# A change to a kernel

A Trainium2 kernel in raw Bass. Each change is traced through the code before it is run; then its result is given, and at the end why.

## The inputs

From the reference program:

~~~python
D_MODEL = 1024
BATCH = 1
SEQ = 256
DEPTH = 1
N_MEM = 256
SB_HEADS = 8
SB_HEAD_DIM = 64
SB_WIDTH = SB_HEADS * SB_HEAD_DIM
ML_HEADS = 4
ML_HEAD_DIM = 128
ML_WIDTH = ML_HEADS * ML_HEAD_DIM
ML_CONV = 4
ML_CHUNK = 128
XA_HEADS = 4
XA_HEAD_DIM = 128
XA_WIDTH = XA_HEADS * XA_HEAD_DIM
N_BRANCH = 3
D_FF = 2816
FF_CONV = 3
Q_BLOCK = 128
EPS = 1e-6
IN_SIZES = (SB_WIDTH, SB_WIDTH, SB_WIDTH, ML_WIDTH, ML_WIDTH, ML_WIDTH, ML_WIDTH,
            ML_HEADS, ML_HEADS, XA_WIDTH, N_BRANCH * D_MODEL)
IN_TOTAL = sum(IN_SIZES)
DEPTH_2 = 2
MEM_LEN = 256
HG_HEADS = 8
HG_KDIM = 128
HG_VDIM = 128
HG_QK_W = HG_HEADS * HG_KDIM
HG_WIDTH = HG_HEADS * HG_VDIM
HG_CHUNK = 64
MLA_HEADS = 8
MLA_NOPE = 64
MLA_ROPE = 32
MLA_VDIM = 64
MLA_WIDTH = MLA_HEADS * MLA_VDIM
MLA_Q_RANK = 256
MLA_KV_RANK = 128
ROPE_THETA = 10000.0
MEM_HEADS = 4
MEM_HDIM = 128
MEM_WIDTH = MEM_HEADS * MEM_HDIM
MIX_WIDTH = HG_WIDTH + MLA_WIDTH + MEM_WIDTH
IN_WIDTH = sum(IN_SIZES_2)
RMS_EPS = 1e-6
def setup_inputs(seed=0):
    out = dict(first_inputs(seed))
    for name, value in second_inputs(seed + 1).items():
        if name != "x":
            out[name + "_2"] = value
    return out
def setup_inputs(seed=0):
    import zlib
    import numpy as np
    out = dict(_drawn_inputs(seed))
    spreads = {}
    factors = {'g_mix': 3.499,
     'ml_conv_b': 8.0,
     'ml_b_i': 64.0,
     'ml_g_out': 8.0,
     'g_mem': 8.0,
     'xa_g_q': 8.0,
     'xa_g_k': 8.0,
     'g_ffn': 3.784,
     'ff_conv_b': 7.596,
     'mem_2': 6.149,
     'hgrn_lb_logits_2': 4.042,
     'hgrn_out_norm_2': 8.0,
     'mla_q_norm_2': 8.0,
     'mla_kv_norm_2': 8.0,
     'w_mla_uq_2': 4.52,
     'w_mla_uk_2': 5.019,
     'w_mla_uv_2': 2.892,
     'w_mem_k_2': 6.875,
     'w_mem_v_2': 5.94}
    for name, (base, spread) in spreads.items():
        noise = np.random.default_rng([zlib.crc32(name.encode()), seed]).standard_normal(out[name].shape)
        drawn = base * np.exp(spread * noise) if base else spread * noise
        out[name] = __import__('jax').numpy.asarray(drawn.astype(out[name].dtype))
    for name, factor in factors.items():
        out[name] = (out[name] * factor).astype(out[name].dtype)
    return out
~~~

## The kernel

This version passes the check below. Parts that the changes do not touch are left out, as marked.

~~~python
import contextlib
import math
import numpy as np
import concourse.bass as bass
from concourse import mybir
F32 = mybir.dt.float32
F32R = mybir.dt.float32r
U32 = mybir.dt.uint32
I32 = mybir.dt.int32
ALU = mybir.AluOpType
ACT = mybir.ActivationFunctionType
AX = mybir.AxisListType
P = 128
SEQ, DM = 256, 1024
NB = SEQ // P
# ... lines 16 to 23 left out
FT = D_FF // P
HG_H, HG_D = 8, 128
# ... lines 26 to 28 left out
TRI = P + P + P
HALVES = (64, 32, 16, 8, 4, 2, 1)
SMALL = HALVES[2:]
def constants():
# ... lines 33 to 56 left out
    at, n = {}, 0
    for name, a in parts.items():
        at[name] = (n, n + a.shape[1])
# ... lines 60 to 69 left out
    return np.ascontiguousarray(table), at, np.ascontiguousarray(tree.reshape(P, -1))
# ... lines 71 to 79 left out
def block1_groups(a):
    w = a["w_in"][0]
    o = {}
    at = 0
    for name, n in (("sbq", 512), ("sbk", 512), ("sbv", 512), ("mlq", 512), ("mlk", 512), ("mlv", 512),
                    ("mlo", 512), ("if", 8), ("xaq", 512), ("gate", 3 * DM)):
        o[name] = at
        at += n
# ... lines 88 to 105 left out
def layer_groups(a, L):
    w = a["w_in_2"][L]
    o = {}
    at = 0
    for name, n in (("hgq", DM), ("hgf", DM), ("hgi", DM), ("hgg", DM), ("ckv", Q_RANK + KV_RANK + ROPE),
                    ("mlag", 512), ("memq", 512), ("memg", 512)):
        o[name] = at
        at += n
# ... lines 114 to 123 left out
    at = [name for name, _ in groups].index("hgg0")
    groups[at:] = [("mlaout0", mlaout[0]), ("hgo0", []), ("hgg0", hg["hgg0"]), ("hgo1", []), ("hgg1", hg["hgg1"]), ("hgo2", []),
                   ("mlaout1", mlaout[1])]
# ... lines 127 to 134 left out
class Signals:
    def __init__(self, new):
# ... lines 137 to 229 left out
        self.mla_ptk = new("mla_ptk")
        self.mla_y = new("mla_y")
        self.mla_g = new("mla_g")
        self.mla_yh = new("mla_yh")
        self.mla_yl = new("mla_yl")
        self.hg_l = new("hg_l")
        self.hg_n = new("hg_n")
        self.hg_x = new("hg_x")
        self.hg_u = new("hg_u")
        self.hg_v = new("hg_v")
        self.hg_f = new("hg_f")
        self.hg_lt = new("hg_lt")
        self.hg_lh = new("hg_lh")
        self.hg_ll = new("hg_ll")
        self.hg_d = new("hg_d")
        self.hg_e = new("hg_e")
        self.hg_z = new("hg_z")
# ... lines 247 to 252 stand in the diff
        self.hg_sc = new("hg_sc")
        self.hg_yl = new("hg_yl")
        self.hg_sq = new("hg_sq")
        self.hg_ss = new("hg_ss")
        self.hg_r = new("hg_r")
        self.hg_y = new("hg_y")
        self.hg_yh = new("hg_yh")
        self.ln_v = new("ln_v")
        self.ln_r = new("ln_r")
        self.ln_s = new("ln_s")
        self.eps_ok = new("eps_ok")
        self.merged = new("merged")
STAGES1, STAGES2 = 8, 5
TURN1 = {"mem": (0, 0), "h": (4, 8), "ml": (8, 16), "mem2": (10, 20), "merged": (14, 28), "ffn": (18, 36), "end": (22, 44)}
TURN2 = {"x": (0, 0), "c": (4, 8), "mem2": (6, 11), "end": (10, 19)}
UNITS = 8
def stack_kernel(nc, a, out):
    groups = [((None, name), ps) for name, ps in block1_groups(a)]
    for L in range(LAYERS):
# ... lines 272 to 275 left out
    for key, ps in groups:
# ... lines 277 to 279 left out
        elif key[1] == "memq":
            runs = [((key[0], name), b, b + 2) for b in (0, 2) for name in ("memq", "memg")]
        elif key[1] == "hgi1":
            runs = [(key, 0, 3), ((key[0], "mlaout0"), 0, 2), (key, 3, 4)]
        elif key[1] in ("hgout1", "memg", "mlaout0"):
# ... lines 285 to 295 left out
    with ctx:
# ... lines 297 to 303 left out
        y_hi = sb("y_hi", [P, FT, SEQ], F32R)
        y_lo = sb("y_lo", [P, FT, SEQ], F32R)
# ... lines 306 to 316 left out
        stat = sb("stat", [P, 256])
# ... lines 318 to 322 left out
        mix = ctx.enter_context(nc.psum_tensor("mix", [P, 4, 512], F32))
# ... lines 324 to 330 left out
        def ar(at, *dims):
            v = arena[:, at:at + math.prod(dims)]
# ... lines 333 to 348 left out
            def link(ins):
                count[0] += 1
                ins.then_inc(sem, 1)
                eng.wait_ge(sem, count[0])
# ... lines 353 to 358 left out
        def bank(name, L=None):
            return proj[place[L, name] % 2][:, :, :]
        def tiles(name, L=None):
            return bank(name, L).rearrange("p b (j t) -> p (b j) t", t=SEQ)
        def stage(n, L):
            return s.mixed, n if L is None else STAGES1 + STAGES2 * L + n
# ... lines 365 to 398 left out
        AT, AC = ar(0, HG_H, TRI), ar(3072, 16, 32)
        HZ = [ar(4096 + n * 2048, 4, 2, SEQ) for n in range(2)]
        HQT, HKT, HV, HGT = ar(14336, 8, SEQ), ar(10240, 8, SEQ), ar(12288, NB, DM), ar(8192, 8, SEQ)
        LNG, LNB = ar(12288, DM), ar(13312, DM)
        LF_hi = y_hi[:, 0:8, :].rearrange("p k t -> p (k t)").rearrange("p (b d) -> p b d", b=NB)
        LF_lo = y_lo[:, 0:8, :].rearrange("p k t -> p (k t)").rearrange("p (b d) -> p b d", b=NB)
        C_hi, C_lo = y_hi[:, 8:11, :], y_lo[:, 8:11, :]
        MEM_hi, MEM_lo = y_hi[:, 14:22, :], y_lo[:, 14:22, :]
        STG8, STG44, STG10, STG16 = arena[0:8, 14336:15360], arena[0:44, 15360:15872], arena[0:10, 15872:16000], arena[0:16, 16000:16128]
        TREE_IN = ar(12288, 2048)
        def halves(mul, u, i):
            l = 4 * (u % 2) + i
            half = P if l == 0 else HALVES[l - 1]
            heads = slice(u // 2 * 2, u // 2 * 2 + 2)
            z = HZ[u % 2][:, i, :, :].rearrange("p h t -> p (h t)").rearrange("p (n s x) -> p n s x", s=2, x=half)
            k, q = HKT[:, heads, :], HQT[:, heads, :]
            kq = bass.AP(tensor=k.tensor, offset=k.offset, ap=[k.ap[0], [2 * half, SEQ // half], [q.offset - k.offset + half, 2], [1, half]])
            return mul(z, z, kq, ALU.mult)
        def pair_of(v, p):
            return v[:, 2 * p:2 * p + 2, :]
        def both(v, b_step, n):
            return bass.AP(tensor=v.tensor, offset=v.offset, ap=[v.ap[0], [TRI, 2], [b_step, 2], [1, n]])
        block = ctx.enter_context(nc.Block())
        @block.sync
        def _(sp):
# ... lines 424 to 437 left out
            for c in range(2):
                cols = slice(c * 512, (c + 1) * 512)
                sp.wait_ge(s.ln_x, 4 * LAYERS - 1 + c)
                sp.dma_start(out[0, P:SEQ, cols], X[:, 1, cols]).then_inc(s.out_done, 16)
            sp.wait_ge(s.out_done, 48)
        @block.gpsimd
        def _(pool):
            pool.wait_ge(s.x_in, 16)
            pool.dma_start(TREE_IN[:, :], a["tree"]).then_inc(s.tree_in, 16)
            pool.dma_start(rowbias[:, 0:4], a["ml_b_i"].to_broadcast([P, 4])).then_inc(s.rows_in, 16)
            pool.dma_start(rowbias[:, 4:8], a["ml_b_f"].to_broadcast([P, 4])).then_inc(s.rows_in, 16)
            pool.dma_start(gout[:, :], a["ml_g_out"].rearrange("l h d -> l (h d)").to_broadcast([P, 512])).then_inc(s.rows_in, 16)
            for b in range(NB):
                pool.dma_start(posi[:, b:b + 1], a["positions_2"][0, b * P:(b + 1) * P].rearrange("(p c) -> p c", c=1)).then_inc(s.rows_in, 16)
            mem2 = a["mem_2"][0].rearrange("(b p) d -> p b d", p=P)
            pool.wait_ge(s.ml_s, 1)
            pool.dma_start(MEM2_AT[None], mem2).then_inc(s.mem2_in, 16)
            for L in range(LAYERS):
                if L + 1 < LAYERS:
                    pool.wait_ge(*(stage(8, None) if L == 0 else stage(STAGES2, L - 1)))
# ... lines 458 to 464 stand in the diff
                pool.dma_start(LNB[:, :], a["ln_b_2"][L:L + 1, :].to_broadcast([P, DM])).then_inc(s.ln_in, 16)
# ... lines 466 to 472 stand in the diff
                    pe.wait_ge(evac[g % 2], g // 2)
                o_feature, o_token = tiles(name, L), bank(name, L)
                total = sum(piece_dims(loads)[0] for loads in ps)
                seen = sum(piece_dims(loads)[0] for loads in ps[:begin_at])
                k0 = tile0 + seen
                for n in range(begin_at, end_at):
                    loads = ps[n]
                    slot = at[n] % SPLIT
                    pe.wait_ge(s.w_lo, at[n] + 1)
                    k, cols = piece_dims(loads)
                    if ready is not None:
                        ready(seen + k)
                    wh = whi[slot][:, 0:k * cols].rearrange("p (k c) -> p k c", c=cols)
                    wl = wlo[slot][:, 0:k * cols].rearrange("p (k c) -> p k c", c=cols)
                    last = None
                    if name.rstrip("0123456789") in FEATURE_MAJOR:
                        rows = min(cols, P)
                        for j in range(cols // rows):
                            o = o_feature[0:rows, j, :]
                            for i in range(k):
                                begin, end = seen + i == 0, seen + i == total - 1
                                wc = slice(j * rows, (j + 1) * rows)
                                mm(o, wh[:, i, wc], hi[:, k0 + i, :], start=begin and j % 2 == 0, stop=False, skip_group_check=True)
                                mm(o, wh[:, i, wc], lo[:, k0 + i, :], start=False, stop=False, skip_group_check=True)
                                last = mm(o, wl[:, i, wc], hi[:, k0 + i, :], start=False, stop=end, skip_group_check=True)
                    else:
                        for b in range(NB):
                            o = o_token[:, b, 0:cols]
                            tb = slice(b * P, (b + 1) * P)
                            for i in range(k):
                                begin, end = seen + i == 0, seen + i == total - 1
                                mm(o, hi[:, k0 + i, tb], wh[:, i, :], start=begin, stop=False)
                                mm(o, hi[:, k0 + i, tb], wl[:, i, :], start=False, stop=False)
# ... lines 506 to 511 stand in the diff
            def project_by_block(name, L, hi, lo, begin_at, half):
                ps, at, o_token = shape[L, name], number[L, name], bank(name, L)
                for b in range(NB):
                    tb = slice(b * P, (b + 1) * P)
                    k0 = sum(piece_dims(loads)[0] for loads in ps[:begin_at])
                    for n in range(begin_at, len(ps)):
                        pe.wait_ge(s.w_lo, at[n] + 1)
                        k, cols = piece_dims(ps[n])
                        wh = whi[at[n] % SPLIT][:, 0:k * cols].rearrange("p (k c) -> p k c", c=cols)
                        wl = wlo[at[n] % SPLIT][:, 0:k * cols].rearrange("p (k c) -> p k c", c=cols)
                        o = o_token[:, b, 0:cols]
                        for i in range(k):
                            end = n == len(ps) - 1 and i == k - 1
                            mm(o, hi[:, k0 + i, tb], wh[:, i, :], start=False, stop=False)
                            mm(o, hi[:, k0 + i, tb], wl[:, i, :], start=False, stop=False)
                            last = mm(o, lo[:, k0 + i, tb], wh[:, i, :], start=False, stop=end)
                        if b == NB - 1:
                            last.then_inc(s.w_used, 1)
                        elif n == len(ps) - 1:
                            last.then_inc(half, 1)
                        k0 += k
            def turn(n, src, tile0=0):
                for k in range(tile0, tile0 + n):
                    for b in range(NB):
                        last = nc.tensor.transpose(mix[:, k // 2, (k % 2) * SEQ + b * P:(k % 2) * SEQ + (b + 1) * P], src(k, b), ident)
                    if k % 2 or k == tile0 + n - 1:
# ... lines 538 to 557 left out
            def values(V, W, heads):
                for hh, h in enumerate(heads):
# ... lines 560 to 571 left out
            project("xak", None, MEM_hi, MEM_lo, ready=lambda k: pe.wait_ge(s.mem_lo, k))
# ... lines 573 to 601 left out
            for grp, more in enumerate((("mlq", "mlk"), ("mlv", "mlo"))):
# ... lines 603 to 607 left out
                for hh in range(4):
                    h = 4 * grp + hh
                    rows = slice(64 * (h % 2), 64 * (h % 2) + 64)
# ... lines 611 to 653 left out
            project("out00", None, y_hi, y_lo, 4)
# ... lines 655 to 660 left out
            project("out01", None, y_hi, y_lo, 4)
# ... lines 662 to 677 left out
            for c in range(2):
                project(f"out2{c}", None, y_hi, y_lo, 0)
            for c in range(2):
                project(f"gate1{c}", None, act_hi, act_lo)
            for c in range(2):
                project(f"out1{c}", None, y_hi, y_lo, 8)
# ... lines 684 to 688 left out
            project("o0", None, act_hi, act_lo, ready=lambda k: pe.wait_ge(s.merged_lo, k))
# ... lines 690 to 694 left out
            project("up0", None, act_hi, act_lo, ready=lambda k: pe.wait_ge(s.ffn_lo, k))
            for c in range(1, FT // 2):
                project(f"up{c}", None, act_hi, act_lo)
            project("down0", None, y_hi, y_lo, ready=lambda k: pe.wait_ge(s.ff_l, (k + 1) // 2))
            project("down1", None, y_hi, y_lo, part=(0, 5))
            def layer(L):
# ... lines 701 to 703 left out
                if L == 0:
                    pe.wait_ge(*out_of("down0", None))
                    turn(KT // 2, lambda k, b: X[:, b, k * P:(k + 1) * P], 0)
                    project("down1", None, y_hi, y_lo, part=(5, 11), half=s.tok_half)
                    project("memq", L, act_hi, act_lo, ready=x_ready, part=(0, 2))
# ... lines 709 to 711 left out
                    project("memq", L, act_hi, act_lo, ready=x_ready, part=(2, 4))
                    project("memg", L, act_hi, act_lo, part=(2, 4))
                else:
# ... lines 715 to 717 left out
                    for part in ((0, 2), (2, 4)):
                        project("memq", L, act_hi, act_lo, ready=x_ready, part=part)
# ... lines 720 to 730 left out
                for c in range(2):
                    project(f"memout{c}", L, y_hi, y_lo)
# ... lines 733 to 785 left out
                def turn_logs(half):
                    for b in range(NB):
                        for j in range(4):
                            last = nc.tensor.transpose(mix[:, 2 + b, j * P:(j + 1) * P], HL[:, 4 * half + j, b * P:(b + 1) * P], ident)
# ... lines 790 to 792 left out
                def decays(u, begin, end):
                    pair, four = u // 2, u % 2
                    if u % 4 == 0 and begin == 0:
                        pe.wait_ge(s.hg_ll, 4 * L + (4 if u else 2))
                    for i in range(begin, end):
                        n, h, b = 4 * u + i, 2 * pair + i // 2, i % 2
                        if n >= 2:
                            pe.wait_ge(s.hg_e, 32 * L + n - 1)
                        o = mix[:, n % 2, :]
                        levels = tree[:, b, 4 * four:4 * four + 4, :].rearrange("p l t -> p (l t)")
                        mm(o, LF_hi[:, b, h * P:(h + 1) * P], levels, start=True, stop=False)
                        mm(o, LF_lo[:, b, h * P:(h + 1) * P], levels, start=False, stop=True).then_inc(s.hg_d, 1)
                pe.wait_ge(s.hg_f, L + 1)
                turn_logs(0)
                pe.wait_ge(s.mla_yl, L + 1)
                project("mlaout0", L, y_hi, y_lo, 8, part=(0, 1))
                pe.wait_ge(s.mla_g, 2 * L + 2)
                decays(0, 0, 2)
                turn_logs(1)
                pe.wait_ge(*stage(4, L))
# ... lines 813 to 848 stand in the diff
                    pe.wait_ge(s.hg_at, 4 * L + p + 1)
                    if p % 2 == 0:
                        pe.wait_ge(*out_of(f"hgi{p // 2}", L))
                    if p < 3:
                        g = place[L, f"hgo{p}"]
                        pe.wait_ge(evac[g % 2], g // 2)
                    for hd in range(2):
                        h = 2 * p + hd
                        o = pair_bank(p)[:, 0, hd * SEQ:(hd + 1) * SEQ]
                        mm(o, HV[:, 0, h * P:(h + 1) * P], AT[:, h, 0:SEQ], start=True, stop=False)
                        last = mm(o[:, P:SEQ], HV[:, 1, h * P:(h + 1) * P], AT[:, h, SEQ:TRI], start=False, stop=True)
                    last.then_inc(s.hg_o, 1)
                def squares(p):
                    pe.wait_ge(s.hg_sq, 4 * L + p + 1)
                    mm(pair_bank(p)[:, 1, :], ones, pair_of(HKT, p), start=True, stop=True).then_inc(s.hg_ss, 1)
                def y_ready(k):
# ... lines 865 to 870 stand in the diff
                        gates(4)
                    elif u < 7:
                        gates(u + 1)
                    else:
                        project("mlaout1", L, y_hi, y_lo, 8, part=(0, 1))
                    decays(u, 2, 4)
                    if u == 4:
# ... lines 878 to 893 stand in the diff
                squares(3)
                project("hgout0", L, y_hi, y_lo, ready=y_ready, part=(1, 3))
                project("hgout1", L, y_hi, y_lo, part=(0, 1))
                project("hgout0", L, y_hi, y_lo, ready=y_ready, part=(3, 4))
                if L + 1 < LAYERS:
                    project("hgout1", L, y_hi, y_lo, part=(1, 4), half=s.tok_half)
                else:
                    project_by_block("hgout1", L, y_hi, y_lo, 1, s.tok_half)
                if L + 1 < LAYERS:
                    project("memk", L, MEM_hi, MEM_lo)
            for L in range(LAYERS):
                layer(L)
        @block.scalar
        def _(act):
            fn = nc.scalar.activation
            split = [0]
            def split_until(n):
# ... lines 911 to 938 left out
            def turned(what, L, n, dst, scale, at=0):
                banks, _ = TURN1[what] if L is None else TURN2[what]
                if L is not None:
                    banks += TURN1["end"][0] + TURN2["end"][0] * L
                for k in range(at, at + n):
# ... lines 944 to 957 left out
            def attend_out(i, PB, y0, gated):
                for n in range(2):
# ... lines 960 to 965 left out
                    fn(y_hi[:, y0 + 2 * n:y0 + 2 * n + 2, :], src, ACT.Copy).then_inc(s.at_yh, 1)
# ... lines 967 to 1033 left out
            for grp in range(2):
# ... lines 1035 to 1053 left out
                fn(y_hi[:, 4 + 2 * grp:6 + 2 * grp, :], mix[:, 0, :].rearrange("p (j t) -> p j t", t=SEQ), ACT.Copy).then_inc(s.sb_yh, 1)
# ... lines 1055 to 1061 left out
            def gate(br, c, before=None):
                if before is not None:
# ... lines 1064 to 1079 left out
            turned("ml", None, 4, y_hi[:, 8:12, :], lambda k: 1.0)
# ... lines 1081 to 1104 left out
            def hidden_upper(c):
                act.wait_ge(s.ff_m, c + 1)
                fn(y_hi[:, 2 * c:2 * c + 2, :], FG[c % 2], ACT.Copy).then_inc(s.ff_h, 1)
# ... lines 1108 to 1124 left out
            def layer(L):
# ... lines 1126 to 1153 left out
                leave("hgq0", L, HQT[:, 0:4, :])
# ... lines 1155 to 1166 left out
                def below_one(half):
                    h = slice(4 * half, 4 * half + 4)
                    act.wait_ge(*out_of(f"hgf{half}", L))
                    link(fn(HT[:, h, :], HF[:, h, :], ACT.Abs))
                    return fn(HT[:, h, :], HT[:, h, :], ACT.Exp, scale=-1.0)
                def below_bound(half):
                    h = slice(4 * half, 4 * half + 4)
                    act.wait_ge(s.hg_u, 2 * L + half + 1)
                    return fn(HX[:, h, :], HX[:, h, :], ACT.Exp, scale=-1.0)
                def shares(grp):
                    act.wait_ge(s.mla_m, 2 * L + grp + 1)
                    for hh in range(4):
                        for b, cols in enumerate((slice(0, P), slice(P, TRI))):
# ... lines 1180 to 1185 left out
                def latent_out(grp):
                    act.wait_ge(s.mla_g, 2 * L + grp + 1)
                    fn(y_hi[:, 8 + 2 * grp:10 + 2 * grp, :], LY[grp], ACT.Copy).then_inc(s.mla_yh, 1)
# ... lines 1189 to 1206 left out
                leave("hgq1", L, HQT[:, 4:8, :])
# ... lines 1208 to 1214 left out
                def log_forget(half):
                    act.wait_ge(s.hg_lt, 2 * L + half + 1)
                    for b in range(NB):
                        fn(LF_hi[:, b, half * 512:half * 512 + 512], mix[:, 2 + b, :], ACT.Copy).then_inc(s.hg_lh, 1)
                def keys(b, e):
                    act.wait_ge(s.hg_n, L + 1)
                    for j in range(b, e):
                        fn(HKT[:, j, :], HKT[:, j, :], ACT.Exp, bias=cur[:, 12 + j:13 + j]).then_inc(s.hg_x, 1)
                def weights(u, b, e):
                    if u >= 2 and b == 0:
                        act.wait_ge(s.hg_pr, 8 * L + u - 1)
                    for i in range(b, e):
                        act.wait_ge(s.hg_d, 32 * L + 4 * u + i + 1)
                        fn(HZ[u % 2][:, :, i // 2, (i % 2) * P:(i % 2 + 1) * P], mix[:, i % 2, :].rearrange("p (l t) -> p l t", l=4), ACT.Exp).then_inc(s.hg_e, 1)
                def pair_bank(p):
                    return bank(f"hgo{p}", L) if p < 3 else mix[:, 0:2, :]
                def square(p):
                    act.wait_ge(s.hg_o, 4 * L + p + 1)
                    fn(pair_of(HKT, p), pair_bank(p)[:, 0, :].rearrange("p (h t) -> p h t", h=2), ACT.Square).then_inc(s.hg_sq, 1)
                def sums(p):
                    act.wait_ge(s.hg_ss, 4 * L + p + 1)
                    act.wait_ge(s.hg_w, 4 * L + p + 1)
                    fn(pair_of(HKT, p), pair_bank(p)[:, 1, :].rearrange("p (h t) -> p h t", h=2), ACT.Copy).then_inc(out_of(f"hgo{p}", L)[0], 1)
                def rounded(p):
                    act.wait_ge(s.hg_y, 4 * L + p + 1)
                    fn(pair_of(y_hi, p), pair_of(HQT, p), ACT.Copy).then_inc(s.hg_yh, 1)
# ... lines 1241 to 1253 left out
                for u in range(1, UNITS):
# ... lines 1255 to 1282 left out
                link(logs(HKT[:, 0:4, :], HKT[:, 0:4, :]))
                roots(HKT[:, 0:4, :]).then_inc(s.hg_r, 2)
                square(2)
                nc.scalar.preload_act_table(ACT.Ln)
                split_until(ahead_of("mlaout1", L, 0))
# ... lines 1288 to 1290 left out
                logs(pair_of(HKT, 2), pair_bank(2)[:, 1, :].rearrange("p (h t) -> p h t", h=2)).then_inc(out_of("hgo2", L)[0], 1)
# ... lines 1292 to 1294 left out
                roots(pair_of(HKT, 2)).then_inc(s.hg_r, 1)
                split_until(ahead_of("mlaout1", L, 1))
# ... lines 1297 to 1299 left out
                link(logs(pair_of(HKT, 3), pair_bank(3)[:, 1, :].rearrange("p (h t) -> p h t", h=2)))
                roots(pair_of(HKT, 3)).then_inc(s.hg_r, 1)
# ... lines 1302 to 1312 left out
        def _(dve):
            tt, ts, stt = nc.vector.tensor_tensor, nc.vector.tensor_scalar, nc.vector.scalar_tensor_tensor
            copy = nc.vector.tensor_copy
            split = [0]
            def split_until(n):
                while split[0] < n:
# ... lines 1319 to 1321 left out
                    tt(wlo[c % SPLIT][:, 0:w], raw[c % SLOTS][:, 0:w], f32(whi[c % SPLIT][:, 0:w]), ALU.subtract).then_inc(s.w_lo, 1)
# ... lines 1323 to 1328 left out
            def turned(what, L, n, hi, lo, scale, at=0, each=None):
                _, ntiles = TURN1[what] if L is None else TURN2[what]
                if L is not None:
                    ntiles += TURN1["end"][1] + TURN2["end"][1] * L
                for k in range(at, at + n):
                    if k % 2 == 0:
                        dve.wait_ge(s.tr_hi, ntiles + min(k + 2, at + n))
                    src = mix[:, k // 2, (k % 2) * SEQ:(k % 2 + 1) * SEQ]
                    if scale is None:
                        last = tt(lo[:, k, :], src, f32(hi[:, k, :]), ALU.subtract)
                    else:
                        last = stt(lo[:, k, :], src, scale(k), f32(hi[:, k, :]), ALU.mult, ALU.subtract)
                    if each is not None:
# ... lines 1342 to 1354 left out
            def attend_out(i, PB, y0, gate):
                for n in range(2):
                    hs = slice(2 * n, 2 * n + 2)
                    src = mix[:, n, :].rearrange("p (h t) -> p h t", h=2)
                    if gate is not None:
# ... lines 1360 to 1363 left out
                    y = slice(y0 + 2 * n, y0 + 2 * n + 2)
                    last = tt(y_lo[:, y, :], src, f32(y_hi[:, y, :]), ALU.subtract)
# ... lines 1366 to 1376 left out
            copy(cols1[:, 0:3, :].rearrange("p v k -> p (v k)"), mix[:, 0, 0:24]).then_inc(s.mixed, 1)
# ... lines 1378 to 1391 left out
            copy(cols1[:, 3:8, :].rearrange("p v k -> p (v k)"), mix[:, 0, 24:64])
            copy(cols2[:, :, :].rearrange("p v k -> p (v k)"), mix[:, 1, 0:176])
            copy(cols3[:, :], mix[:, 2, 0:10])
            copy(lb[:, 0:2, :].rearrange("p v k -> p (v k)"), mix[:, 2, 16:32]).then_inc(s.par_ok, 1)
# ... lines 1396 to 1398 left out
            tt(LBX[:, 0:8], lb[:, 0, :], lb[:, 1, :], ALU.subtract)
            tt(LBX[:, 8:16], lb[:, 1, :], lb[:, 0, :], ALU.subtract).then_inc(s.lb_a, 1)
            nc.vector.memset(cur[:, 4:12], NEG)
            nc.vector.memset(cur[:, 12:20], 0.0)
            copy(cur[:, 0:1], cols3[:, 2:3])
            copy(cur[:, 1:3], cols3[:, 4:6])
            copy(cur[:, 3:4], cols3[:, 8:9])
            dve.wait_ge(s.lb_b, 1)
            link(stt(LBX, LBX, 0.0, LBL, ALU.max, ALU.add))
# ... lines 1408 to 1410 left out
            link(copy(posf, posi[:, :]))
# ... lines 1412 to 1415 left out
            link(copy(turns[:, :], k))
            link(copy(k, turns[:, :]))
            for part in TURN_PARTS:
                link(stt(ang, k, -part, ang, ALU.mult, ALU.add))
# ... lines 1420 to 1440 left out
            def convolve(taps):
                for d in taps:
                    for j in range(8):
                        if d == 0:
                            last = ts(CV[:, j, :], PRE[:, j, :], cols1[:, 6, j:j + 1], cols1[:, 7, j:j + 1], ALU.mult, ALU.add)
                        else:
                            last = stt(CV[:, j, d:SEQ], PRE[:, j, 0:SEQ - d], cols1[:, 6 - d, j:j + 1], CV[:, j, d:SEQ], ALU.mult, ALU.add)
# ... lines 1448 to 1450 left out
            for grp, more in enumerate((("mlq", "mlk"), ("mlv", "mlo"))):
# ... lines 1452 to 1455 left out
                link(tt(SBB, SBB, SBA, ALU.subtract))
# ... lines 1457 to 1468 left out
                y = slice(4 + 2 * grp, 6 + 2 * grp)
                tt(y_lo[:, y, :], mix[:, 0, :].rearrange("p (j t) -> p j t", t=SEQ), f32(y_hi[:, y, :]), ALU.subtract)\
# ... lines 1471 to 1474 left out
            copy(ROWS[0][0:8, :], tiles("if")[0:8, 0, :]).then_inc(out_of("if", None)[0], 1)
# ... lines 1476 to 1483 left out
            link(stt(LF.rearrange("p (b h) -> p b h", b=NB), IF[:, :, 4:8], 0.0, l8, ALU.min, ALU.subtract))
# ... lines 1485 to 1488 left out
            tt(acol.rearrange("p (b h) -> p b h", b=NB), IF[:, :, 0:4], mix[:, 2, 0:8].rearrange("p (b h) -> p b h", b=NB), ALU.subtract)
# ... lines 1490 to 1492 left out
            for n in range(8):
                d = 1 << n
                copy(r4[dst][:, 0:d], r4[src][:, 0:d])
# ... lines 1496 to 1501 left out
            copy(emt, mix[:, 2, 16:24])
# ... lines 1503 to 1507 left out
            def branch(br, c):
                name, cols = f"out{br}{c}", slice(c * 512, (c + 1) * 512)
# ... lines 1510 to 1521 left out
            link(stt(MLW, mix[:, 0:4, 0:TRI], ML_D ** -0.5, MLD, ALU.mult, ALU.mult))
# ... lines 1523 to 1545 left out
            turned("ml", None, 4, y_hi[:, 8:12, :], y_lo[:, 8:12, :], None).then_inc(s.mixed, 1)
# ... lines 1547 to 1570 left out
            def hidden_lower(c):
                dve.wait_ge(s.ff_h, c + 1)
                y = slice(2 * c, 2 * c + 2)
                tt(y_lo[:, y, :], FG[c % 2], f32(y_hi[:, y, :]), ALU.subtract).then_inc(s.ff_l, 1)
            for c in range(FT // 2):
# ... lines 1576 to 1580 left out
                for d in (1, 2):
                    for j in range(4):
                        t = 2 * c + j % 2 + FT * (j // 2)
                        u = FU[c % 2][:, j, d:SEQ]
                        last = stt(u, tiles(name)[:, j, 0:SEQ - d], cols2[:, 2 - d, t:t + 1], u, ALU.mult, ALU.add)
# ... lines 1586 to 1593 left out
            def layer(L):
# ... lines 1595 to 1634 left out
                for b in range(NB):
# ... lines 1636 to 1642 left out
                    tt(t1, r[0], r[1], ALU.subtract)
# ... lines 1644 to 1652 left out
                    tt(k1, v[0], v[1], ALU.subtract)
                    link(tt(k2, v[2], v[3], ALU.add))
                    last = copy(LK[:, b, :, NOPE:QK_D], over(t, MLA_H))
# ... lines 1656 to 1658 left out
                def bound_gap(half):
                    dve.wait_ge(*out_of(f"hgf{half}", L))
                    h = slice(4 * half, 4 * half + 4)
                    for j in range(4 * half, 4 * half + 4):
                        last = ts(HX[:, j, :], HF[:, j, :], cur[:, 4 + j:5 + j], None, ALU.subtract)
                    link(last)
                    stt(HX[:, h, :], HX[:, h, :], -1.0, HX[:, h, :], ALU.mult, ALU.max).then_inc(s.hg_u, 1)
# ... lines 1666 to 1668 left out
                def maxima(grp):
                    dve.wait_ge(s.mla_s, 2 * L + grp + 1)
                    link(stt(LS, mix[:, 0:4, 0:TRI], QK_D ** -0.5, over(cst("hide"), 4), ALU.mult, ALU.add))
# ... lines 1672 to 1683 left out
                def latent_lower(grp, signal):
                    dve.wait_ge(s.mla_yh, 2 * L + grp + 1)
                    y = slice(8 + 2 * grp, 10 + 2 * grp)
                    tt(y_lo[:, y, :], LY[grp], f32(y_hi[:, y, :]), ALU.subtract).then_inc(signal, 1)
                def logs_lower(half):
                    for b in range(NB):
                        dve.wait_ge(s.hg_lh, 4 * L + 2 * half + b + 1)
                        cols = slice(half * 512, half * 512 + 512)
                        tt(LF_lo[:, b, cols], mix[:, 2 + b, :], f32(LF_hi[:, b, cols]), ALU.subtract).then_inc(s.hg_ll, 1)
# ... lines 1693 to 1696 left out
                link(stt(HT, HF, 0.0, HT, ALU.min, ALU.subtract))
# ... lines 1698 to 1703 left out
                for j in range(HG_H):
                    last = ts(HL[:, j, :], HF[:, j, :], cur[:, 4 + j:5 + j], 0.0, ALU.subtract, ALU.min)
# ... lines 1706 to 1708 left out
                dve.wait_ge(s.hg_v, L + 1)
                link(tt(HX, HX, HL, ALU.subtract))
                tt(HL, HT, HX, ALU.add).then_inc(s.hg_f, 1)
                split_until(ahead_of("hgi0", L, 2))
                latent_gated(1)
                split_until(ahead_of("hgi0", L, 3))
                logs_lower(0)
                latent_lower(1, s.mixed)
                split_until(ahead_of("hgi1", L, 0))
                dve.wait_ge(s.mla_pt, 2 * L + 2)
                tt(HKT, HT, HF, ALU.subtract).then_inc(s.hg_n, 1)
                logs_lower(1)
                dve.wait_ge(*done("mlaout0", L))
                tt(X[:, :, 0:512], bank("mlaout0", L), X[:, :, 0:512], ALU.add).then_inc(out_of("mlaout0", L)[0], 1)
                split_until(ahead_of("hgi1", L, 1))
                def factors(u):
                    dve.wait_ge(s.hg_e, 32 * L + 4 * u + 4)
# ... lines 1726 to 1733 stand in the diff
                        dve.wait_ge(s.hg_cp, 8 * L + u)
                    pair = u // 2
                    heads = slice(2 * pair, 2 * pair + 2)
                    ac = AC[:, 4 * pair:4 * pair + 4, :]
# ... lines 1738 to 1754 stand in the diff
                    dve.wait_ge(s.hg_cp, 8 * L + 2 * p + 2)
                    for j in range(4):
                        rows = slice(32 * j, 32 * j + 32)
                        last = copy(both(AT[rows, heads, 32 * j:32 * j + 32], SEQ, 32), AC[rows, 4 * p:4 * p + 4, :].rearrange("p (h b) t -> p h b t", b=2))
                    last.then_inc(s.hg_at, 1)
                def gated(p):
                    dve.wait_ge(s.hg_sq, 4 * L + p + 1)
                    o = bank(f"hgo{p}", L)[:, 0, :] if p < 3 else mix[:, 0, :]
                    tt(pair_of(HQT, p), o.rearrange("p (h t) -> p h t", h=2), pair_of(HGT, p), ALU.mult).then_inc(s.hg_w, 1)
                def scaled(p):
                    dve.wait_ge(s.hg_r, 4 * L + max(p + 1, 2))
                    dve.wait_ge(s.hg_w, 4 * L + p + 1)
                    stt(pair_of(HQT, p), pair_of(HQT, p), cur[:, 0:1], pair_of(HKT, p), ALU.mult, ALU.mult).then_inc(s.hg_y, 1)
                def lower(p):
                    dve.wait_ge(s.hg_yh, 4 * L + p + 1)
                    tt(pair_of(y_lo, p), pair_of(HQT, p), f32(pair_of(y_hi, p)), ALU.subtract).then_inc(s.hg_yl, 1)
                for u in range(UNITS):
                    if u == 5:
                        dve.wait_ge(*out_of("hgg0", L))
                        gated(0)
                    if u == 6:
                        gated(1)
                    factors(u)
# ... lines 1778 to 1784 stand in the diff
                    if u in (2, 4, 6):
                        diagonal(u // 2 - 1)
                    if u in (1, 2, 3):
                        split_until(ahead_of("hgg0", L, u - 1))
                    if u == 4:
                        split_until(ahead_of("hgg1", L, 0))
                    if u in (5, 6):
                        split_until(ahead_of("hgg1", L, u - 3))
                keep(UNITS - 1)
                dve.wait_ge(*out_of("hgg1", L))
                gated(2)
                scaled(0)
                diagonal(3)
                lower(0)
                split_until(ahead_of("mlaout1", L, 0))
                scaled(1)
                dve.wait_ge(*done("mlaout1", L))
                tt(X[:, :, 512:1024], bank("mlaout1", L), X[:, :, 512:1024], ALU.add).then_inc(out_of("mlaout1", L)[0], 1)
                lower(1)
                gated(3)
                scaled(2)
                split_until(ahead_of("mlaout1", L, 1))
                lower(2)
                split_until(ahead_of("hgout0", L, 0))
                scaled(3)
                lower(3)
                add_to_x("hgout0", L)
                def normed(b):
# ... lines 1813 to 1821 stand in the diff
                        stt(X[:, b, cols], X[:, b, cols], r, LNB[:, cols], ALU.mult, ALU.add).then_inc(s.ln_x, 1)
                st = stat[:, 128:152].rearrange("p (b c s) -> p b c s", b=NB, c=2)
                dve.wait_ge(*out_of("hgout0", L))
                for b in range(NB):
                    nc.vector.bn_stats(st[:, b, 0, :], X[:, b, 0:512])
                if L + 1 < LAYERS:
                    copy(cur[:, 0:1], cols3[:, 3:4])
                    copy(cur[:, 1:3], cols3[:, 6:8])
                    copy(cur[:, 3:4], cols3[:, 9:10])
                    copy(cur[:, 4:20], lb[:, 2:4, :].rearrange("p v k -> p (v k)"))
                split_until(pieces_until("hgout1", L))
                for b in range(NB):
                    if b:
                        dve.wait_ge(*done("hgout1", L))
                    else:
                        dve.wait_ge(s.tok_half, L + 2)
                    x = X[:, b, 512:1024]
# ... lines 1839 to 1874 left out
~~~

## The check

Each version is built for the chip and then run in the instruction-level simulator with its race detector on. The run must end, and the outputs must be finite and agree with the reference within bounds. A version can fail by a data race, a semaphore race, a deadlock, NaN or inf, wrong values, a read of memory that it has not written, or a refusal by the build. The simulator fills memory that was never written with NaN and refuses most reads of bytes that still belong to an earlier tile.

## Change 1, to the kernel above

~~~diff
--- before.py
+++ after.py
@@ -247,6 +247,7 @@
         self.hg_zero = new("hg_zero")
         self.hg_pr = new("hg_pr")
         self.hg_cp = new("hg_cp")
+        self.hg_outer = new("hg_outer")
         self.hg_at = new("hg_at")
         self.hg_o = new("hg_o")
         self.hg_w = new("hg_w")
@@ -458,7 +459,7 @@
                     pool.dma_start(MEM2_AT[L], mem2).then_inc(s.mem2_in, 16)
                 pool.wait_ge(s.hg_lt, 2 * L + 2)
                 pool.wait_ge(s.hg_n, L + 1)
-                pool.wait_ge(s.hg_z, 8 * L + 1)
+                pool.wait_ge(s.hg_z, 32 * L + 4)
                 nc.gpsimd.memset(arena[:, 0:3584], 0.0).then_inc(s.hg_zero, 1)
                 pool.wait_ge(s.hg_o, 4 * L + 4)
                 pool.dma_start(LNG[:, :], a["ln_g_2"][L:L + 1, :].to_broadcast([P, DM])).then_inc(s.ln_in, 16)
@@ -466,7 +467,7 @@
         @block.tensor
         def _(pe):
             mm = nc.tensor.matmul
-            def project(name, L, hi, lo, tile0=0, ready=None, part=None, half=None):
+            def project(name, L, hi, lo, tile0=0, ready=None, part=None, half=None, amid=None):
                 g, ps, at = place[L, name], shape[L, name], number[L, name]
                 begin_at, end_at = part or (0, len(ps))
                 if g >= 2 and begin_at == 0:
@@ -506,6 +507,8 @@
                                 last = mm(o, lo[:, k0 + i, tb], wh[:, i, :], start=False, stop=end)
                             if half is not None and n == len(ps) - 1 and b == 0:
                                 last.then_inc(half, 1)
+                            if amid is not None and b == 0:
+                                amid()
                     last.then_inc(s.w_used, 1)
                     k0 += k
                     seen += k
@@ -813,36 +816,46 @@
                 project("mlaout0", L, y_hi, y_lo, 8, part=(1, 2))
                 decays(0, 2, 4)
                 project("hgi1", L, act_hi, act_lo, part=(3, 4))
-                def products(u):
-                    pair, four = u // 2, u % 2
-                    pe.wait_ge(s.hg_z, 8 * L + u + 1)
+                def inner(u, levels):
                     low = 0 if u == UNITS - 1 else 2
-                    if 0 < u < UNITS - 1:
-                        pe.wait_ge(s.hg_cp, 8 * L + u)
-                    elif u == 0:
-                        pe.wait_ge(s.hg_ll, 4 * L + 4)
-                    Z = HZ[u % 2]
                     for hd in range(2):
-                        h = 2 * pair + hd
-                        if four == 0:
-                            z = Z[:, 0, hd, :]
-                            last = mm(mix[:, 2, hd * P:(hd + 1) * P], z[:, 0:P], z[:, P:SEQ], start=True, stop=True)
-                            for b in range(NB):
-                                z = Z[:, 1, hd, b * P:(b + 1) * P]
-                                at = SEQ + (2 * hd + b) * 64
-                                mm(mix[0:64, 2, at:at + 64], z[:, 0:64], z[:, 64:P], start=True, stop=True)
-                                z, at = Z[:, 2, hd, b * P:(b + 1) * P], (2 * hd + b) * 32
-                                for n in range(2):
-                                    mm(mix[64 * n:64 * n + 32, 3, at:at + 32], z[:, 64 * n:64 * n + 32], z[:, 64 * n + 32:64 * n + 64], start=True, stop=True)
-                        for l in ((3,) if four == 0 else (4, 5, 6, 7, 8)):
-                            zk, zq = (Z[:, l % 4, hd, :],) * 2 if l < 8 else (HKT[:, h, :], HQT[:, h, :])
-                            at_bank, at = (3, P) if l == 3 else (low, (l - 4) * P) if l < 8 else (low + 1, 0)
+                        h = 2 * (u // 2) + hd
+                        for l in levels:
+                            zk, zq = (HZ[u % 2][:, l % 4, hd, :],) * 2 if l < 8 else (HKT[:, h, :], HQT[:, h, :])
+                            at_bank, at = (3, (l // 8 + 1) * P) if l in (3, 8) else (low, (l - 4) * P)
                             at += hd * 64
                             for b in range(NB):
                                 for j in range(4):
                                     t = slice(b * P + 32 * j, b * P + 32 * j + 32)
                                     last = mm(mix[32 * j:32 * j + 32, at_bank, at + 32 * b:at + 32 * b + 32], zk[:, t], zq[:, t], start=True, stop=True)
-                    last.then_inc(s.hg_pr, 1)
+                    return last
+                def outer_products(u):
+                    pe.wait_ge(s.hg_z, 32 * L + 4 * u + 4)
+                    if u:
+                        pe.wait_ge(s.hg_cp, 8 * L + u)
+                    else:
+                        pe.wait_ge(s.hg_ll, 4 * L + 4)
+                    inner(u, (8,))
+                    Z = HZ[0]
+                    for hd in range(2):
+                        z = Z[:, 0, hd, :]
+                        mm(mix[:, 2, hd * P:(hd + 1) * P], z[:, 0:P], z[:, P:SEQ], start=True, stop=True)
+                        for b in range(NB):
+                            z = Z[:, 1, hd, b * P:(b + 1) * P]
+                            at = SEQ + (2 * hd + b) * 64
+                            mm(mix[0:64, 2, at:at + 64], z[:, 0:64], z[:, 64:P], start=True, stop=True)
+                            z, at = Z[:, 2, hd, b * P:(b + 1) * P], (2 * hd + b) * 32
+                            for n in range(2):
+                                mm(mix[64 * n:64 * n + 32, 3, at:at + 32], z[:, 64 * n:64 * n + 32], z[:, 64 * n + 32:64 * n + 64], start=True, stop=True)
+                    inner(u, (3,)).then_inc(s.hg_pr, 1)
+                def early_products(u):
+                    pe.wait_ge(s.hg_z, 32 * L + 4 * u + 2)
+                    pe.wait_ge(s.hg_outer, 4 * L + u // 2 + 1)
+                    inner(u, (4, 5))
+                def late_products(u):
+                    pe.wait_ge(s.hg_z, 32 * L + 4 * u + 4)
+                    pe.wait_ge(s.hg_cp, 8 * L + u)
+                    inner(u, (6, 7)).then_inc(s.hg_pr, 1)
                 def pair_bank(p):
                     return bank(f"hgo{p}", L) if p < 3 else mix[:, 0:2, :]
                 def outputs(p):
@@ -865,6 +878,8 @@
                     pe.wait_ge(s.hg_yl, 4 * L + k // 2)
                 for u in range(1, UNITS):
                     decays(u, 0, 2)
+                    if u % 2 == 0:
+                        early_products(u - 1)
                     if u < 4:
                         gates(u - 1)
                     elif u == 4:
@@ -878,16 +893,19 @@
                         squares(0)
                     if u in (3, 5):
                         outputs(u // 2 - 1)
-                    products(u - 1)
+                    if u % 2:
+                        outer_products(u - 1)
+                    else:
+                        late_products(u - 1)
                     if u == 3:
                         gates(3)
                     if u == 4:
                         gates(5)
                     if u == 6:
                         squares(1)
+                early_products(UNITS - 1)
                 outputs(2)
-                products(UNITS - 1)
-                project("mlaout1", L, y_hi, y_lo, 8, part=(1, 2))
+                project("mlaout1", L, y_hi, y_lo, 8, part=(1, 2), amid=lambda: late_products(UNITS - 1))
                 squares(2)
                 outputs(3)
                 project("hgout0", L, y_hi, y_lo, ready=y_ready, part=(0, 1))
@@ -1726,8 +1744,15 @@
                     if u % 2 == 0:
                         dve.wait_ge(s.hg_x, 8 * L + u + 2)
                     for i in range(4):
-                        last = halves(tt, u, i)
-                    last.then_inc(s.hg_z, 1)
+                        if u % 2 and i == 2:
+                            keep_widest(u - 1)
+                        halves(tt, u, i).then_inc(s.hg_z, 1)
+                def keep_widest(u):
+                    heads = slice(u, u + 2)
+                    dve.wait_ge(s.hg_pr, 8 * L + u + 1)
+                    if u == 0:
+                        dve.wait_ge(s.hg_zero, L + 1)
+                    copy(AT[:, heads, P:SEQ], mix[:, 2, 0:SEQ].rearrange("p (h t) -> p h t", h=2)).then_inc(s.hg_outer, 1)
                 def keep(u):
                     dve.wait_ge(s.hg_pr, 8 * L + u + 1)
                     if u == UNITS - 1:
@@ -1738,17 +1763,18 @@
                     def masked(l, src):
                         return nc.vector.copy_predicated(ac, over(level[:, l - 3, :], 4), src.rearrange("p (n t) -> p n t", n=4))
                     if u % 2 == 0:
-                        copy(AT[:, heads, P:SEQ], mix[:, 2, 0:SEQ].rearrange("p (h t) -> p h t", h=2))
                         copy(both(AT[0:64, heads, 64:P], SEQ, 64), mix[0:64, 2, SEQ:512].rearrange("p (h b t) -> p h b t", h=2, b=2))
                         for n in range(2):
                             rows = slice(64 * n, 64 * n + 32)
                             copy(both(AT[rows, heads, 64 * n + 32:64 * n + 64], SEQ, 32), mix[rows, 3, 0:P].rearrange("p (h b t) -> p h b t", h=2, b=2))
-                        last = masked(3, mix[:, 3, P:2 * P])
+                        link(masked(3, mix[:, 3, P:2 * P]))
+                        last = masked(8, mix[:, 3, 2 * P:3 * P])
                     else:
                         low = 0 if u == UNITS - 1 else 2
                         for l in range(4, 8):
-                            link(masked(l, mix[:, low, (l - 4) * P:(l - 3) * P]))
-                        last = masked(8, mix[:, low + 1, 0:P])
+                            last = masked(l, mix[:, low, (l - 4) * P:(l - 3) * P])
+                            if l < 7:
+                                link(last)
                     last.then_inc(s.hg_cp, 1)
                 def diagonal(p):
                     heads = slice(2 * p, 2 * p + 2)
@@ -1778,7 +1804,6 @@
                     if u == 0:
                         split_until(ahead_of("mlaout0", L, 0))
                     if u == 1:
-                        dve.wait_ge(s.hg_zero, L + 1)
                         split_until(ahead_of("hgi1", L, 3))
                     if u:
                         keep(u - 1)
@@ -1813,9 +1838,9 @@
                     r, x = stat[:, 76 + b:77 + b], X[:, b, :]
                     dve.wait_ge(s.ln_in, 32 * L + 32)
                     dve.wait_ge(s.ln_v, 2 * L + b + 1)
+                    stt(x, x, stat[:, 72 + 2 * b:73 + 2 * b], LNG, ALU.subtract, ALU.mult).then_inc(s.ln_s, 1)
                     dve.wait_ge(s.ln_r, 2 * L + b + 1)
                     nc.vector.reciprocal(r, r).then_inc(s.ln_s, 1)
-                    stt(x, x, stat[:, 72 + 2 * b:73 + 2 * b], LNG, ALU.subtract, ALU.mult).then_inc(s.ln_s, 1)
                     dve.wait_ge(s.ln_s, 4 * L + 2 * b + 2)
                     for c in range(2):
                         cols = slice(c * 512, (c + 1) * 512)
~~~

### Trace

1. Hunks in order.
   - Semaphore `hg_outer` is added.
   - The pool's wait before the memset of `arena[:, 0:3584]` becomes `hg_z >= 32L+4`.
   - `project` gains `amid`, called after block b=0 in the token-major branch.
   - `products(u)` is split into `outer_products` (levels 0, 1, 2, 3, 8; mix banks 2 and 3), `early_products` (levels 4, 5) and `late_products` (levels 6, 7), with level 8 moving to bank 3 columns 256:384.
   - `early_products(u-1)` is issued after `decays(u, 0, 2)` for even u. The tail for u=7 is reordered.
   - `factors` increments `hg_z` four times a unit, and `keep_widest` runs before i=2 of odd units.
   - `keep` loses the widest copy, and level 8 moves to its even branch.
   - The `hg_zero` wait moves.
   - In `normed`, the `stt` moves ahead of the reciprocal.

2. `hg_z` counts. Each `halves(tt, u, i).then_inc(s.hg_z, 1)` gives 32 per layer. Unit 0 ends at 4, unit 1 passes 6 after i=1 and ends at 8, and unit 7 ends at 32. `late_products` and `outer_products` wait for 32L+4u+4. `early_products` waits for 32L+4u+2, and levels 4 and 5 are `Z[:, 0]` and `Z[:, 1]`, exactly the planes i=0 and 1. The pool's 32L+4 is the old end of unit 0. The printed counts agree.

3. Is the memset ordered before the first AT write? `keep_widest(0)` waits for `hg_zero >= L+1` before its copy, and `keep(0)` follows on the same engine. AT occupies 0:3072 and AC 3072:3584, both inside the memset. The moved wait covers both writers.

4. Does `keep_widest` deadlock? At DVE u=1 it waits for `hg_pr >= 1`, from `outer_products(0)` in PE iteration 1. PE needs `hg_z >= 4`, `hg_ll`, `decays(1)` and `gates(0)` first. The split for `hgi1` piece 3 now comes after this wait. Number `hgi1` piece 0 as a. `mlaout0` piece 1 is then a+4, and it had to be split by `ahead_of("hgi1", L, 0)` for the DVE wait on `done("mlaout0", L)` to end. The lookahead is therefore at least 5, if it is uniform (its definition is left out). `ahead_of("mlaout0", L, 0)` in iteration 0 then reaches a+8, covering `hgi1` piece 3 (a+5) and the first gate piece (a+6). At u=3, 5 and 7 the old `keep(u-1)` waited for the same count with no split between. No cycle appears.

5. Tail. `early_products(7)` needs `hg_z` 30 and `hg_outer` 4L+4. `keep_widest(6)` needs `hg_pr` 7, given in PE iteration 7 before it. `mlaout1` piece 1, up to its block b=0, now precedes the last `hg_pr`. Its low half lies two pieces past `hgg1` piece 3, inside the same lookahead, already split at u=6. `late_products(7)` waits for `hg_cp` 8L+7 from `keep(6)`, in DVE iteration 7. This part proceeds.

6. ACT's reuse of HZ: `weights(u)` waits for `hg_pr >= 8L+u-1`, the final matmul group of unit u-2. Matmuls complete in program order, so the early levels are finished too. In unit 7, `low = 0` puts levels 4 and 5 in bank 0. `hg_z` 30 implies that DVE had seen `hg_e` 32, so ACT's reads of banks 0 and 1 are over.

7. Bytes in bank 2. Level 0 is columns 0:256, and level 1 is `mix[0:64, 2, at:at + 64]` with `at = SEQ + ...`, columns 256:512. Early levels 4 and 5 of units 1, 3 and 5 land at 0:128 and 128:256. `keep_widest` frees 0:256, and `hg_outer` orders that copy before the overwrite. By bytes there is no overlap with level 1.

8. Is bank 2 otherwise idle for DVE? Follow unit 1.
   - DVE in `factors(1)`: i=0 (`hg_z` 5), i=1 (6), `keep_widest(0)` (`hg_outer` 1), i=2, i=3, the split, then `keep(0)`. The latter executes `copy(both(AT[0:64, heads, 64:P], SEQ, 64), mix[0:64, 2, SEQ:512]...)`, a read of bank 2, quadrants 0 and 1.
   - PE after `outer_products(0)`: `decays(2, 0, 2)` with n=8, 9 waits for `hg_e` 7 and 8, already reached because `factors(1)` waited for 8. `early_products(1)` then waits for `hg_z` 6 and `hg_outer` 1, both met before `keep(0)` begins.
   - It writes `mix[32*j:32*j+32, 2, ...]` in all four quadrants. `hg_cp` 1, the signal that ends `keep(0)`, is awaited only in `late_products(1)`.

   So nothing orders the PE writes against the DVE read of the same bank and quadrants.

9. Do disjoint columns excuse it? The Trainium skill's PSUM page says that a TensorE write and a VectorE read of one bank × quadrant collide even at disjoint columns, and that guarding must be by bank and quadrant, not by address. In units 1 to 6 the old `products` waited for `hg_cp >= 8L+u` before writing bank 2, and its last unit went to banks 0 and 1. `gated` waits for `hg_sq` although it and `square` both only read `pair_bank`. The kernel elsewhere keeps banks exclusive.

10. Middle and last trips. Units 3 and 5 repeat the pattern: `early_products(3)` waits for `hg_outer` 2 while `keep(2)` reads bank 2. `gates(3)` lies before it on PE but signals nothing that `keep(2)` needs. Unit 7 uses bank 0 and escapes.

11. Remaining places.
    - Level 8 at bank 3 256:384 is clear of level 2 (0:128) and level 3 (128:256). `masked(8, mix[:, 3, 2 * P:3 * P])` matches and is linked behind level 3.
    - The odd branch links levels 4 to 6, and 7 signals.
    - The widest copy's AT columns 128:256 are disjoint from 64:128 and 320:384.
    - In `normed`, the `stt` needs the mean and LNG, both awaited. Both increments still arrive before `ln_s >= 4L+2b+2`.

12. Weighing. Values, counts and liveness hold on the printed lines. The one fault is `early_products` for units 1, 3 and 5 writing bank 2 while `keep` of the preceding unit may read it. The missing order holds on every schedule, though actual overlap depends on timing and the bytes are disjoint. The forecast is a report of a PSUM bank conflict in layer 0, first at unit 1. The remaining doubt is whether the detector judges by bank or only by bytes.

Verdict before the run: it fails with a data race (chance of passing: 30 in 100).

### Result

The version failed with a data race.

~~~text
PsumBankConflict: PSUM bank conflict (core 0): PE WRITE(mix) and the earlier DVE READ(mix) both use PSUM bank 6, partitions 0-31, and nothing orders them: the earlier instruction is DVE instruction #657 and engine PE is only synchronized with DVE instructions through #652.
Prior Instruction I-11304 : DVE TensorCopy wait:S[hg_pr]>=1 out=[dt.float32@arena_set+64:[[16384, 64], [384, 2], [256, 2], [1, 64]]] in=[dt.float32@mix_set+1280:[[2048, 64], [1, 256]]] 
Current Instruction I-5237 :  PE Matmult wait:S[hg_outer]>=1 out=[dt.float32@mix_set+1024:[[2048, 32], [1, 32]]] in=[dt.float32@arena_set+6144:[[16384, 128], [1, 32]], dt.float32@arena_set+6144:[[16384, 128], [1, 32]]] start_tensor_calc=True stop_tensor_calc=True tile_size=(128, 32) tile_position=(0, 0) 
~~~

## Trying a fix

Step 8 found this: DVE TensorCopy #657 is `keep(0)`'s level-1 copy (`mix_set+1280`), and the PE Matmult at `mix_set+1024` waits only for `hg_outer` 1, covering DVE through #652. `hg_outer` must follow every bank-2 read; waiting for `hg_cp` instead would undo the early products.

~~~diff
--- before.py
+++ after.py
@@ -1753,5 +1753,6 @@
                     if u == 0:
                         dve.wait_ge(s.hg_zero, L + 1)
-                    copy(AT[:, heads, P:SEQ], mix[:, 2, 0:SEQ].rearrange("p (h t) -> p h t", h=2)).then_inc(s.hg_outer, 1)
+                    copy(AT[:, heads, P:SEQ], mix[:, 2, 0:SEQ].rearrange("p (h t) -> p h t", h=2))
+                    copy(both(AT[0:64, heads, 64:P], SEQ, 64), mix[0:64, 2, SEQ:512].rearrange("p (h b t) -> p h b t", h=2, b=2)).then_inc(s.hg_outer, 1)
                 def keep(u):
                     dve.wait_ge(s.hg_pr, 8 * L + u + 1)
@@ -1764,5 +1765,4 @@
                         return nc.vector.copy_predicated(ac, over(level[:, l - 3, :], 4), src.rearrange("p (n t) -> p n t", n=4))
                     if u % 2 == 0:
-                        copy(both(AT[0:64, heads, 64:P], SEQ, 64), mix[0:64, 2, SEQ:512].rearrange("p (h b t) -> p h b t", h=2, b=2))
                         for n in range(2):
                             rows = slice(64 * n, 64 * n + 32)
~~~

Both bank-2 reads of an even unit now precede `hg_outer`, and the even branch of `keep` reads only bank 3, so early writes of units 1, 3 and 5 follow all of them. The moved copy still follows `hg_zero`, writes AT bytes disjoint from the other copies and precedes `hg_cp` for `diagonal`. No count or wait changes. The remaining risk is a second fault that stopped runs never reached, in the tail around `amid` or in `normed`. Chance of passing: 87 in 100.

The patched version passed the check.

The run confirms that the order now suffices for the detector in every unit; the patched version was not run on a chip. The patch cures the fault: both reads of bank 2 precede `hg_outer`. It gives up part of the overlap, since the early products and the i=2 and i=3 `halves` of odd units now also follow the level 1 copy. Units 3 and 5 share these lines, so no other place needs mending; unit 7 shares them too, but its early products write bank 0 and did not have the fault.

## Why change 1 failed

The rule that decides the case is the one on the Trainium skill's PSUM page: engines must be kept apart by bank × quadrant, not by address. Before the change, `products` waited for `hg_cp >= 8L+u` in units 1 to 6 and for `hg_ll >= 4L+4` in unit 0, and the last unit used banks 0 and 1. On a chip an actual overlap raises `PSUM_COLLISION` and mostly gives the reader wrong data, by that page; whether the timing overlaps was not run.

The trace in hindsight. Step 8 decided it and holds, as does step 9, which supplied the bank × quadrant rule. The first run settles step 12's doubt: for this PE write and DVE read in PSUM the detector judges by bank and partitions, not bytes.

Step 4 and the lookahead in step 5 rested on the left-out `ahead_of`; the patched version, with the same placement of `split_until`, ran to its end in the simulator. Units 3 and 5 in step 10 have the same pattern but were not named by the message. The pass shows no second fault behind the first, in the tail or in `normed`.

To carry over. When a change replaces one wait covering a PSUM bank with an earlier signal for part of it, list every read and write of that bank × quadrant by the other engines that the old wait covered, and check that the new signal, or another order, still covers each, disjoint columns included.
